# A change to a kernel

A Trainium2 kernel in raw Bass. Each change is traced through the code before it is run; then its result is given, and at the end why.

## The inputs

From the reference program:

~~~python
D_MODEL = 1024
BATCH = 1
SEQ = 512
DEPTH = 2
HEAD_DIM = 64
N_RET = 6
N_NSA = 6
N_KV = 2
HPG = N_NSA // N_KV
N_GM = 4
GM_DIM = 64
RET_W = N_RET * HEAD_DIM
NSA_W = N_NSA * HEAD_DIM
GM_W = N_GM * GM_DIM
MIX_W = RET_W + NSA_W + GM_W
RET_CHUNK = 128
CMP_LEN = 32
CMP_STRIDE = 16
SEL_BLOCK = 64
N_SEL = 16
WINDOW = 512
Q_BLOCK = 128
GM_CHUNK = 128
N_BUCKETS = 32
MAX_DISTANCE = 128
ROPE_THETA = 10000.0
D_FF = -(-8 * D_MODEL // (3 * 256)) * 256
SPLIT_SIZES = (RET_W, RET_W, RET_W, RET_W, NSA_W, 3 * 2 * N_KV * HEAD_DIM, 3 * N_NSA, 2 * GM_W)
IN_W = sum(SPLIT_SIZES)
EPS = 1e-6
BIG = 1e9
NEG = -1e30
GRID_W = 64
CTX_LEN = 256
N_MIXERS = 2
N_DN_LAYERS = (DEPTH + N_MIXERS - 1) // N_MIXERS
N_DA_LAYERS = DEPTH // N_MIXERS
DN_HEADS = 8
DN_DK = 128
DN_DV = 128
DN_CONV = 5
DN_CHUNK = 64
DA_HEADS = 8
DA_DIM = 64
DA_QBLOCK = 128
ROPE_BASE = 10000.0
FFN_HIDDEN = -(-(8 * D_MODEL) // (3 * 256)) * 256
DEEPNORM_ALPHA = (2.0 * DEPTH) ** 0.25
LN_EPS = 1e-5
def setup_inputs(seed=0):
    out = dict(first_inputs(seed))
    for name, value in second_inputs(seed + 1).items():
        if name != "x":
            out[name + "_2"] = value
    return out
def setup_inputs(seed=0):
    import zlib
    import numpy as np
    out = dict(_drawn_inputs(seed))
    spreads = {}
    factors = {'nsa_q_gain': 8.0,
     'nsa_k_gain': 8.0,
     'gm_b': 6.254,
     'ffn_norm': 2.891,
     'ada_b_2': 6.155,
     'dn_norm_g_2': 31.318,
     'da_lambda_2': 4.493,
     'da_subln_g_2': 30.404,
     'rel_bias': 2.91}
    for name, (base, spread) in spreads.items():
        noise = np.random.default_rng([zlib.crc32(name.encode()), seed]).standard_normal(out[name].shape)
        drawn = base * np.exp(spread * noise) if base else spread * noise
        out[name] = jnp.asarray(drawn.astype(out[name].dtype))
    for name, factor in factors.items():
        out[name] = (out[name] * factor).astype(out[name].dtype)
    return out
~~~

## The kernel

This version passes the check below. Parts that the changes do not touch are left out, as marked.

~~~python
import math
import numpy as np
import concourse.bass as bass
from concourse import mybir
from concourse.alu_op_type import AluOpType as ALU
F32 = mybir.dt.float32
F32R = mybir.dt.float32r
ACT = mybir.ActivationFunctionType
AX = mybir.AxisListType
P = 128
EPS = 1e-6
D = 1024
KT = D // P
# ... lines 14 to 16 left out
NT2 = (SEQ + CTX) // P
# ... lines 18 to 37 left out
HALF = 4
# ... lines 39 to 44 left out
N_SM = _at
# ... lines 46 to 53 left out
    out, at = {}, 0
# ... lines 55 to 58 left out
C2, N_C2 = table(("tri", 256), ("gmask", 256), ("imask", 256), ("b16", 64), ("corner16", 64), ("eye", 64), ("zero_eye", 64), ("norm_g", 128),
                  ("ln", 48))
DN, N_DN = table(("conv", 60), ("alog", 8), ("dt", 8))
N_WAB = 2 * 16
C3, N_C3 = table(("subln_column", 1))
C0 = {"ident": (0, 128), "ones": (128, 128)}
# ... lines 65 to 70 left out
class Arena:
    def __init__(self, tensor, start, end):
        self.tensor, self.at, self.end = tensor, start, end
    def take(self, *shape):
        n = int(np.prod(shape))
        start, self.at = self.at, self.at + n
        assert self.at <= self.end, (self.at, self.end)
        v = self.tensor[:, start:start + n]
        if len(shape) == 2:
            v = v.rearrange("p (a b) -> p a b", b=shape[1])
        elif len(shape) == 3:
            v = v.rearrange("p (a b c) -> p a b c", b=shape[1], c=shape[2])
        return v
class Chained:
    def __init__(self, eng, sem):
        self.eng, self.sem, self.n = eng, sem, 0
    def link(self, instruction):
        self.n += 1
        instruction.then_inc(self.sem, 1)
        self.eng.wait_ge(self.sem, self.n)
def cols(table, tile, name, *shape):
    at, n = table[name]
    v = tile[:, at:at + n]
    if len(shape) == 2:
        v = v.rearrange("p (a b) -> p a b", b=shape[1])
    return v
class Semaphores:
    def __init__(self, nc):
        sem = nc.alloc_semaphore
# ... lines 100 to 128 left out
        self.o_ps = sem("o_ps")
        self.combined_pool = sem("combined_pool")
        self.heads_copied = sem("heads_copied")
        self.mods_loaded = sem("mods_loaded")
        self.ov_ps = sem("ov_ps")
        self.ab_ps = sem("ab_ps")
        self.mods_ready = sem("mods_ready")
# ... lines 136 to 141 stand in the diff
        self.exps_ready = sem("exps_ready")
        self.pt_ready = sem("pt_ready")
        self.lam_exps_ready = sem("lam_exps_ready")
        self.lam_loaded = sem("lam_loaded")
        self.log_decay_ready = sem("log_decay_ready")
        self.qkv_silu = sem("qkv_silu")
        self.lam_sums_ready = sem("lam_sums_ready")
# ... lines 149 to 259 left out
def build(nc, T):
# ... lines 261 to 264 left out
    S = Semaphores(nc)
    k.S = S
    def place(name, n, dtype=F32):
# ... lines 268 to 278 left out
    with nc.sbuf_tensor("arena", [P, ARENA], F32) as arena:
        pass
    hidden_operands = place("hidden_operands", ARENA, F32R)
    k.arena_operands = hidden_operands
    k.psum = nc.alloc_psum_tensor("psum", [P, 8, 512], F32)
    k.ps = k.psum[:, :, :]
    k.ring, k.ring_lo, k.hi = [[v[:, PIECE * i:PIECE * (i + 1)] for i in range(n)]
                               for v, n in ((pieces_in, RING), (pieces_lo, RING), (pieces_hi, 2))]
    k.x = Arena(x_mem, 0, NT2 * D).take(NT2, D)
    k.xt_operands = xt_operands
    xr = Arena(xt_operands, 0, 2 * KT * NT2 * P)
    k.xTh, k.xTl = xr.take(KT, NT2 * P), xr.take(KT, NT2 * P)
    k.value = lambda v: bass.AP(xt_mem, v.offset, v.ap)
    k.hs = Arena(hidden_operands, 0, 4 * SEQ).take(4, SEQ).rearrange("p (a b) c -> p a b c", b=2)
    tiles = Arena(xt_operands, 0, 2 * KT * SEQ).take(16, SEQ)
    k.hs_ring = [(k.hs[:, i, 0], k.hs[:, i, 1]) for i in range(2)] + [(tiles[:, 2 * i], tiles[:, 2 * i + 1]) for i in range(8)]
    k.hs_short = Arena(hidden_operands, 0, 4 * SEQ).take(8, 2 * P).rearrange("p (a b) c -> p a b c", b=2)
    common = Arena(arena, ARENA - N_C0 - 256, ARENA)
    arena_end = common.at
    k.c0 = common.take(N_C0)
    k.ident = cols(C0, k.c0, "ident")
    k.ones = cols(C0, k.c0, "ones")
    k.small = common.take(256)
    k.x1 = k.x[:, 0:NT1, :]
    xr = Arena(xt_operands, 0, 2 * KT * SEQ)
    k.x1h, k.x1l = xr.take(KT, SEQ), xr.take(KT, SEQ)
    k.mix = Arena(xt_mem, xr.at, xr.at + NT1 * D).take(NT1, D)
    k.back_x = x_mem[:, NT1 * D:NT2 * D]
    k.back_xt = xt_mem[:, 0:2 * KT * SEQ]
    lasting = Arena(arena, arena_end - N_C1 - N_SM - N_NSA * (512 + NT1 * 32) - NT1 * 18 - 8, arena_end)
    work_end = lasting.at
    k.c1 = lasting.take(N_C1)
    k.sm = lasting.take(N_SM)
    k.bias = lasting.take(N_NSA, 512)
    k.biasc = lasting.take(N_NSA, NT1, 32)
    k.gates = lasting.take(NT1, 18)
    k.gains = lasting.take(8)
    a = Arena(arena, 0, work_end)
# ... lines 317 to 319 left out
    b = Arena(arena, 4 * SEQ, work_end)
    k.hid = b.take(FT, SEQ)
    k.silu = b.take(2, SEQ)
    k.hn = Arena(arena, 0, work_end).take(NT1, D)
# ... lines 324 to 335 left out
    k.st = lambda h, j: bt[:, 1280 * (h % 4) + (0, 512, 896, 1152)[j]:1280 * (h % 4) + (512, 896, 1152, 1280)[j]]
# ... lines 337 to 346 left out
    ada = Arena(xt_mem, 2 * KT * SEQ, 2 * KT * SEQ + NT1 * D)
# ... lines 348 to 436 left out
def take_split(k, pe, slot, n):
    pe.wait_ge(k.S.lo_ready, n + QUARTERS if n else 1)
    return k.hi[n % 2], k.ring_lo[slot[0] % RING]
# ... lines 440 to 450 left out
def spin_pe(k, pe, moving, bank, n):
    for _ in range(n):
        signal_later(k, pe.matmul(k.ps[:, bank, :], k.ident, moving, start=True, stop=True))
# ... lines 454 to 458 left out
def split_dve(k, e, n, with_lo=True):
    dve, S = e.eng, k.S
# ... lines 461 to 466 left out
    e.link(dve.tensor_copy(k.hi[n % 2], k.ring[i]))
# ... lines 468 to 470 left out
class FirstPiece:
# ... lines 472 to 478 left out
    def copy(self, q):
        k, e = self.k, self.e
        e.eng.tensor_copy(self.part(k.hi[0], q), self.part(k.ring[self.i], q)).then_inc(e.sem, 1)
        e.n += 1
    def quarter(self):
# ... lines 484 to 492 left out
        e.eng.tensor_tensor(self.part(k.ring_lo[self.i], q), self.part(k.ring[self.i], q),
                            self.part(k.hi[0], q).bitcast(F32), ALU.subtract).then_inc(k.S.lo_ready, 1)
# ... lines 495 to 498 left out
def split_lo_dve(k, e, n, i):
    e.eng.tensor_tensor(k.ring_lo[i], k.ring[i], k.hi[n % 2].bitcast(F32), ALU.subtract).then_inc(k.S.lo_ready, 1)
# ... lines 501 to 503 left out
    act, S, T = e.eng, k.S, k.T
# ... lines 505 to 524 left out
    dve, S = e.eng, k.S
# ... lines 526 to 532 left out
    S = k.S
# ... lines 534 to 538 left out
    S = k.S
# ... lines 540 to 543 left out
    S = k.S
# ... lines 545 to 547 left out
    S = k.S
# ... lines 549 to 554 left out
def flips_pe(k, pe, h):
    S = k.S
# ... lines 557 to 561 left out
    flip = cols(C1, k.c1, "flip")
    for i, (at, n) in enumerate(((0, 512), (512, 384))):
        last = pe.matmul(k.ps[:, flip_bank(h) + i, 0:n], flip, k.hankel[:, h, at:at + n], start=True, stop=True)
    last.then_inc(S.flip_ps, 1)
def flips_dve(k, dve, h):
    S = k.S
# ... lines 568 to 572 left out
        at = 415 - P * i
        ins = dve.tensor_copy(k.biasc[:, h, i, 0:N_CMP], flipped[:, at:at + 16 * (N_CMP - 1) + 1:16])
    ins.then_inc(S.flip_taken, 1)
class Turn:
# ... lines 577 to 582 left out
    def each(self):
        return [(n, kt, t0, slice(t0 * P, (t0 + m) * P)) for n, (kt, t0, m) in enumerate(self.jobs)]
class TurnPe:
# ... lines 586 to 588 left out
    def upto(self, count):
        ahead = len(self.turn.banks)
        while self.n < min(count, len(self.turn.jobs)):
# ... lines 592 to 598 left out
            for t in range(m):
                last = self.pe.transpose(self.turn.bank(self.k, self.n)[:, t * P:(t + 1) * P],
                                         self.src[:, t0 + t, kt * P:(kt + 1) * P], self.k.ident)
# ... lines 602 to 609 left out
    act, S = e.eng, k.S
# ... lines 611 to 616 left out
def turn_scaled_dve(k, e, dst, turn, scale=None, halfway=None, before={}):
    dve, S = e.eng, k.S
    for n, kt, t0, span in turn.each():
# ... lines 620 to 623 left out
        hi, lo = dst[0][:, kt, span].bitcast(F32), dst[1][:, kt, span]
        dve.wait_ge(S.x_hi_ready, n + 1)
        if scale:
            ins = dve.scalar_tensor_tensor(lo, turn.bank(k, n), scale(kt), hi, ALU.mult, ALU.subtract)
        else:
            ins = dve.tensor_tensor(lo, turn.bank(k, n), hi, ALU.subtract)
        ins.then_inc(S.x_lo_ready, 1)
def turn_shifted_act(k, e, dst, turn, scale, shift, before={}):
    act, S = e.eng, k.S
# ... lines 633 to 638 left out
def turn_shifted_dve(k, e, dst, turn, before={}):
    dve, S = e.eng, k.S
    def rest(n):
        _, kt, t0, span = turn.each()[n]
        lo = dst[1][:, kt, span]
        dve.wait_ge(S.x_hi_ready, n + 1)
        dve.tensor_tensor(lo, k.value(lo), dst[0][:, kt, span].bitcast(F32), ALU.subtract).then_inc(S.x_lo_ready, 1)
# ... lines 646 to 656 left out
    act, S = e.eng, k.S
# ... lines 658 to 667 left out
    dve, S = e.eng, k.S
# ... lines 669 to 672 left out
def norm_gain(k, name):
    return k.small[:, 240:248] if name == "attn_norm" and k.layer else cols(SM, k.sm, name)
def rms_act(k, e, name, turn):
    act, S = e.eng, k.S
# ... lines 677 to 682 left out
def rms_dve(k, e, name, turn, before={}):
    dve, S = e.eng, k.S
# ... lines 685 to 689 left out
    pe, S = e.eng, k.S
# ... lines 691 to 726 left out
        at = NG_AT + 2 * NG * kt
        for part, x in enumerate((k.x1h, k.x1l)):
# ... lines 729 to 736 left out
        last = pe.transpose(k.ps[:, 5, 2 * NG * t:2 * NG * (t + 1)], k.tmp[0:2 * NG, t * P:(t + 1) * P],
                            k.ident[0:2 * NG, 0:2 * NG])
# ... lines 739 to 742 left out
    act, S = e.eng, k.S
# ... lines 744 to 762 left out
def in_t_dve(k, e, _):
    dve, S = e.eng, k.S
# ... lines 765 to 775 left out
    hi, raw = gate_columns(k.hi[0]), gate_columns(k.ring[piece])
# ... lines 777 to 799 left out
def in_tok_pe(k, e, slot):
    pe, S = e.eng, k.S
    nn = len(NORM_GROUPS)
    def statistics(n):
# ... lines 804 to 806 left out
        pe.matmul(k.ps[:, n % 4, :], cols(C1, k.c1, "blk"), k.tmpv(n), start=True, stop=True).then_inc(S.stat_done, 1)
    for c in range(3):
        for part in range(2):
# ... lines 810 to 829 left out
    act, S = e.eng, k.S
# ... lines 831 to 848 left out
        out, ps = k.tok[:, t, c, :], k.ps[:, 4 + n % 4, :]
# ... lines 850 to 857 left out
    dve, S = e.eng, k.S
# ... lines 859 to 882 left out
    S = k.S
# ... lines 884 to 898 left out
    S = k.S
# ... lines 900 to 906 left out
    S = k.S
# ... lines 908 to 913 left out
        last = pe.matmul(k.ps[0:N_CMP, 7, 64 + 64 * g:128 + 64 * g], k.hidc[0:64, 2 + g, 0:N_CMP], w2v[0:64, :],
                         start=True, stop=True)
# ... lines 916 to 922 left out
    S = k.S
# ... lines 924 to 938 left out
    S = k.S
# ... lines 940 to 957 left out
    S = k.S
# ... lines 959 to 980 left out
def retention_pe(k, e, slot):
    pe, S = e.eng, k.S
# ... lines 983 to 991 left out
    def values(p):
# ... lines 993 to 999 left out
        for j in range(NT1):
            for g in range(2):
                h = 2 * p + g
                last = pe.matmul(k.ps[64 * g:64 * g + 64, ret_bank(p), j * P:SEQ], k.tok[:, j, 0, 64 * h:64 * h + 64],
                                 k.st(h, j), start=j == 0, stop=j == NT1 - 1)
        last.then_inc(S.heads_ps, 1)
    def turned_back(p):
        pe.wait_ge(S.heads_copied, p + 1)
        for t in range(NT1):
            last = pe.transpose(k.ps[:, ret_bank(p), P * t:P * t + P], k.ret_turned(p)[:, P * t:P * t + P], k.ident)
# ... lines 1010 to 1026 left out
    act, S = e.eng, k.S
# ... lines 1028 to 1035 left out
def retention_dve(k, e, _):
    dve, S = e.eng, k.S
    decay = cols(C1, k.c1, "decay", 6, 512)
    def decays(p):
        for n, (j, g) in enumerate(RET_SCORES):
# ... lines 1041 to 1045 left out
            dve.tensor_tensor(k.st(h, j), ret_scores(k, j, g), decay[:, h, 0:m], ALU.mult).then_inc(S.st_ready, 1)
# ... lines 1047 to 1069 left out
def retention_scaled_dve(k, dve, e):
    dve.wait_ge(k.S.ostd_ready, 1)
    e.link(dve.reciprocal(k.small[:, 200:224], k.small[:, 176:200]))
    for p in range(RET_PAIRS):
        o = k.mix[:, :, RET_AT + P * p:RET_AT + P * p + P].rearrange("p t (g d) -> p t g d", d=64)
        factor = k.small[:, 200 + 8 * p:208 + 8 * p].rearrange("p (t g) -> p t g", g=2)
        dve.tensor_tensor(o, o, factor.unsqueeze(3).broadcast_to([P, NT1, 2, 64]), ALU.mult).then_inc(k.S.head_scaled, 1)
# ... lines 1077 to 1082 left out
def nsa_pe(k, e, slot, behind_scores):
    pe, S = e.eng, k.S
    def scores(s):
        hp, i, br = PAIRS[s]
        for g in range(2):
            rows = slice(64 * g, 64 * g + 64)
# ... lines 1089 to 1093 left out
    def turn(v):
        nk = pair_keys(v)
        for g in range(2):
# ... lines 1097 to 1099 left out
            for j in range(0, nk, P):
                m = min(P, nk - j)
                last = pe.transpose(k.ps[0:m, 4 + g, j:j + P], k.pexp(v, g)[:, j:j + m], k.ident)
# ... lines 1103 to 1132 left out
    act, S = e.eng, k.S
# ... lines 1134 to 1153 left out
def nsa_dve(k, e, behind_biased):
    dve, S = e.eng, k.S
# ... lines 1156 to 1165 left out
    for s in range(N_PAIRS + 4):
# ... lines 1167 to 1192 left out
        if ends:
# ... lines 1194 to 1196 left out
            dve.tensor_tensor(k.ovs(b), bank[:, :, 0:HD], w.unsqueeze(2).broadcast_to([P, 6, HD]),
                              ALU.mult).then_inc(S.ov_taken, 1)
def nsa_pool(k, e, _=None):
    pool, S = e.eng, k.S
# ... lines 1201 to 1214 left out
def rows_pe(k, e, slot, xT, nt, chunks, turn=None):
    pe, S = e.eng, k.S
    def product(c, part, t, i, w):
        return product3(k, pe, k.ps[:, (c * nt + t) % 8, :], pair(xT, 4 * part + i, slice(t * P, (t + 1) * P)),
                        pair(w, slice(512 * i, 512 * i + 512)), part == 0 and i == 0, part == 1 and i == 3)
    ahead = NT1 if turn else nt
    for c in range(chunks):
        for part in range(2):
# ... lines 1223 to 1225 left out
            if c == 0 and part == 0:
                for i in range(4):
# ... lines 1228 to 1230 left out
                    for t in range(ahead):
                        product(c, part, t, i, w)
            for t in range(ahead if c == 0 and part == 0 else 0, nt):
# ... lines 1234 to 1239 left out
                for i in range(4):
                    if turn and c == 0 and t % 4 == 0:
                        turn.need(4 * part + i, t)
                    last = product(c, part, t, i, w)
# ... lines 1244 to 1254 left out
    S = k.S
# ... lines 1256 to 1267 left out
    dve, S = e.eng, k.S
# ... lines 1269 to 1274 left out
def ffn_pe(k, e, slot, xT, hs, nt, between=None, late=None, turn=None):
    pe, S = e.eng, k.S
    def down(w, c, f, t):
# ... lines 1278 to 1285 left out
        last = product3(k, pe, k.ps[:, 4 * (1 - c) + t, :], pair(hs[j % len(hs)], slice(t * P, (t + 1) * P)),
                        pair(w, slice(512 * (f % 4), 512 * (f % 4) + 512)), f == 0, f == FT - 1)
        if f == FT - 1:
            last.then_inc(S.mm_done, 1)
    for f in range(FT):
# ... lines 1291 to 1293 left out
        for half in range(2):
            for kt in range(KT):
# ... lines 1296 to 1300 left out
                last = product3(k, pe, k.ps[:, 2 * (f % 2) + half, 0:nt * P], pair(w, slice(c, c + P)), pair(xT, kt),
# ... lines 1302 to 1306 left out
    for c, part in [(c, part) for c in range(2) for part in range(6)][:-2]:
# ... lines 1308 to 1318 left out
    for t, part in ((0, 4), (1, 4), (0, 5), (1, 5), (2, 4), (2, 5), (3, 4), (3, 5)):
# ... lines 1320 to 1327 left out
    act, S = e.eng, k.S
# ... lines 1329 to 1350 left out
def ffn_dve(k, e, silu, hid, hs, nt, finish, between=None, late=None, turn=None, normed=False):
    dve, S = e.eng, k.S
    def low(j):
        hi, lo = hs[j % len(hs)]
        dve.wait_ge(S.hs_hi_ready, j + 1)
        dve.tensor_tensor(lo, hid[:, j % FT, :], hi.bitcast(F32), ALU.subtract).then_inc(S.hs_ready, 1)
# ... lines 1357 to 1399 left out
    S = k.S
    buffer = n % 2 if n < len(ADA_AT) else 0
    before = n - 2 if n < len(ADA_AT) else n - 1
# ... lines 1403 to 1408 left out
    S = k.S
# ... lines 1410 to 1423 left out
    S = k.S
# ... lines 1425 to 1431 left out
def ada_turn_pe(k, pe, group, bank):
    S = k.S
# ... lines 1434 to 1436 left out
    for blk in range(4):
        last = pe.transpose(k.ps[:, bank, P * blk:P * blk + P], k.ada_out[:, group, P * blk:P * blk + P], k.ident)
    last.then_inc(S.ada_tr, 1)
def ada_take_dve(k, dve, group):
    S = k.S
# ... lines 1442 to 1446 left out
    S = k.S
# ... lines 1448 to 1452 left out
    pe, S = e.eng, k.S
# ... lines 1454 to 1473 left out
    act, S, T = e.eng, k.S, k.T
# ... lines 1475 to 1484 left out
    act, S, T = e.eng, k.S, k.T
# ... lines 1486 to 1536 left out
            lambda before: rms_dve(k, e, "ffn_norm", FFN1_TURN, before))
    squares_dve(k, e)
def place2(k, arena, arena_end, x_mem):
    lasting = Arena(arena, arena_end - 4 * D - 24 * KT - 1024 - N_C2, arena_end)
    work_end = lasting.at
    k.gt = lasting.take(4, D)
    k.hs_first = Arena(k.arena_operands, work_end, work_end + 2 * D).take(2, NT2 * P)
# ... lines 1544 to 1550 stand in the diff
    k.kc_, k.vc_ = a.take(NT2, HALF, P), a.take(NT2, HALF, P)
    k.oacc = a.take(NT2, HALF, P)
    k.dn = a.take(N_DN)
    k.stat = a.take(12, NT2 * 8)
    k.state = [a.take(HALF, P) for _ in range(2)]
    k.gate_inputs = a.take(NT2, N_WAB)
    k.norm_product = a.take(NT2, HEADS)
    k.wab = k.hs[:, 1, 1, :].rearrange("p (k c) -> p k c", c=2 * N_WAB)
    left = a.at
    b = Arena(x_mem, 0, NT2 * D)
# ... lines 1561 to 1563 left out
    b2 = Arena(arena, left, without_gates)
# ... lines 1565 to 1567 left out
    b = Arena(x_mem, 0, NT2 * D)
    b2 = Arena(arena, left, without_gates)
    b3 = Arena(k.hi_values, 0, 2 * PIECE)
    k.buf = [{}, {}]
    for d in range(2):
        for n in "t qg x0 x1 rr kd vn tb low".split():
            room = b if b.at + 512 <= b.end else b2 if b2.at + 512 <= b2.end else b3
            k.buf[d][n] = room.take(HALF, P)
        for n in "l1 l2".split():
            room = b if b.at + 512 <= b.end else b2 if b2.at + 512 <= b2.end else b3
            k.buf[d][n] = room.take(2, HALF, 64)
        k.buf[d]["l4"] = k.buf[d]["l1"]
    for d in range(2):
        room = b if b.at + 256 <= b.end else b2 if b2.at + 256 <= b2.end else b3
        k.buf[d]["wy"] = room.take(2, HALF, 32)
        for n in "z0 y1".split():
            room = b if b.at + 128 <= b.end else b2 if b2.at + 128 <= b2.end else b3
            k.buf[d][n] = room.take(HALF, 32)
        for n in "l8 lv xc w2 y2".split():
# ... lines 1587 to 1590 left out
            k.buf[d][n] = room.take(HALF, 64)
    a = Arena(arena, 0, work_end)
# ... lines 1593 to 1596 left out
    k.lnrow_at = [Arena(arena, at, at + 2 * D).take(2, D) for at in (FT * NT2 * P - 2 * D, 2 * HEADS * SEQ + 4 * D, 14 * D)]
    a = Arena(arena, 4 * SEQ, work_end)
    k.hid2 = a.take(FT, SEQ)
    k.silu2 = a.take(2, SEQ)
    k.hid_all = Arena(arena, 0, work_end).take(FT, NT2 * P)
    k.hs_all = Arena(k.xt_operands, 0, 2 * KT * NT2 * P).take(HS_ALL * 2, NT2 * P).rearrange("p (a b) c -> p a b c", b=2)
    a = Arena(arena, 0, work_end)
# ... lines 1604 to 1634 left out
def modt_act(k, e, layer, which, nt, before={}):
    turn_shifted_act(k, e, k.both(nt), FFN_TURN[nt], mod_scale(k, layer, which), mod_shift(k, layer, which), before)
def modt_dve(k, e, nt, before={}):
# ... lines 1638 to 1642 left out
def norms_in_mods_dve(k, dve, e):
    S = k.S
    dve.wait_ge(S.mods_loaded, 16)
    e.link(scales_raised_dve(k, dve, 1))
    ln = cols(C2, k.c2, "ln").rearrange("p (n w a) -> p n w a", n=3, w=2)
    part = k.small[:, 224:224 + 2 * KT].rearrange("p (a b) -> p a b", b=2)
    for n, (layer, which) in enumerate(NORMED):
        shift, scale = k.modcol[:, layer, 3 * which, :, :], k.modcol[:, layer, 3 * which + 1, :, :]
        e.link(dve.tensor_tensor(part, scale, ln[:, n, 1, :].unsqueeze(2).broadcast_to([P, KT, 2]), ALU.mult))
        e.link(dve.tensor_tensor(shift, shift, part, ALU.add))
        e.link(dve.tensor_tensor(scale, scale, ln[:, n, 0, :].unsqueeze(2).broadcast_to([P, KT, 2]), ALU.mult))
# ... lines 1654 to 1664 left out
def park_act(k, e):
    act, S, T = e.eng, k.S, k.T
    def constants():
        act.dma_start(k.wab_raw, T["wab"]).then_inc(S.loaded, 16)
        act.dma_start(k.c2, T["c2"]).then_inc(S.loaded, 16)
# ... lines 1670 to 1674 left out
    modt_act(k, e, 0, 0, NT2, before={4: [constants]})
    act.wait_ge(S.loaded, 48)
G_, BETA, PRE, TOT, EPRE, ETOT, NBE, EKD, NBETA, TA, TB, TC = range(12)
def st_(k, i):
    return k.stat[:, i, :].rearrange("p (t c) -> p t c", c=8)
N_QKV = 3 * HALF
# ... lines 1681 to 1683 left out
def head_columns_pe(k, pe, slot, n, segs, turn=None, between=None):
    S = k.S
# ... lines 1686 to 1689 left out
    for s, (at, m, _) in enumerate(segs):
        for kt in range(KT):
# ... lines 1692 to 1696 left out
            last = product3(k, pe, k.ps[:, 2 * (n % 2) + s, 0:m], pair(k.w, slice(col, col + P)),
                            pair((k.xTh, k.xTl), kt, slice(at, at + m)), kt == 0, kt == KT - 1)
# ... lines 1699 to 1705 left out
    for s, (at, m, _) in enumerate(SEGS):
# ... lines 1707 to 1711 left out
def gate_turns_pe(k, pe):
    pe.wait_ge(k.S.tok_taken, 1)
    for t in range(NT2):
        last = pe.transpose(k.ps[:, 6, 2 * N_WAB * t:2 * N_WAB * (t + 1)], k.ab[0:2 * N_WAB, t * P:(t + 1) * P],
                            k.ident[0:2 * N_WAB, 0:2 * N_WAB])
    last.then_inc(k.S.ab_ps, 1)
def decay_sums_pe(k, pe):
    pe.wait_ge(k.S.log_decay_ready, 1)
    g = st_(k, G_)
    for d in range(2):
        pe.matmul(k.ps[:, 7, 24 * d:24 * d + 24], cols(C2, k.c2, "tri", 2, P)[:, d, :], g[:, :, 4 * d:4 * d + 4],
# ... lines 1723 to 1725 left out
    S = k.S
# ... lines 1727 to 1730 left out
        last = pe.matmul(qkv_sums(k, v)[:, t:t + 1], k.sqr[v % 2][:, t * P:(t + 1) * P], k.ones[:, 0:1],
                         start=True, stop=True)
    last.then_inc(S.stat_done, 1)
def head_turned_pe(k, pe, v):
    S = k.S
    pe.wait_ge(S.qkv_silu, v + 1)
    if v >= 5:
        pe.wait_ge(S.tr_taken_act, first_turns(k) + v - 4)
    for t in range(NT2):
        last = pe.transpose(k.ps[:, 6 + t // 4, (t % 4) * P:(t % 4) * P + P], qkv_dst(k, v)[:, t * P:(t + 1) * P], k.ident)
# ... lines 1741 to 1746 stand in the diff
    for n in range(N_QKV + 2):
        if n == N_QKV:
            pe.wait_ge(k.S.mm_taken, N_QKV - 1)
        if n < N_QKV:
            head_columns_pe(k, pe, slot, n, SEGS, turn,
                            between=(lambda: squares_summed_pe(k, pe, n - 2)) if 2 <= n < 10 else None)
        if n == 1 and k.half == 0:
            pe.wait_ge(k.S.tr_taken_act, 2 * KT)
            gate_products_pe(k, pe)
        if n == 2 and k.half == 0:
# ... lines 1757 to 1762 stand in the diff
            head_turned_pe(k, pe, n - 2)
    spin_pe(k, pe, k.c2[:, 0:512], 0, 2)
def qkv_sums(k, v):
    return k.ps[:, 4 + v % 2, 448:448 + NT2]
def qkv_factors(k, v):
    return k.small[:, 128 + NT2 * v:128 + NT2 * (v + 1)]
def group_factors(k, g):
    return k.small[:, 128 + HALF * NT2 * g:128 + HALF * NT2 * (g + 1)]
def by_tile(v):
    return v.rearrange("p (h t) -> p t h", t=NT2)
def log_norms(k):
    return k.small[:, 176:176 + HALF * NT2]
def inverse_norms(k):
    return k.small[:, 200:200 + HALF * NT2]
def gate_values_act(k, act, e):
    S = k.S
    act.wait_ge(S.neg_abs_ready, 1)
    e.link(act.activation(k.stat[:, TB, :], k.stat[:, TB, :], ACT.Exp))
    act.activation(k.stat[:, TB, :], k.stat[:, TB, :], ACT.Ln, bias=k.ones[:, 0:1]).then_inc(S.softplus_ready, 1)
    act.activation(st_(k, BETA), k.gate_inputs[:, :, 16 * k.half + 8:16 * k.half + 16],
                   ACT.Sigmoid).then_inc(S.softplus_ready, 1)
def decay_factors_act(k, act):
    S = k.S
    act.wait_ge(S.prefix_ready, 1)
    act.activation(k.stat[:, EPRE, :], k.stat[:, PRE, :], ACT.Exp)
    act.activation(k.stat[:, ETOT, :], k.stat[:, TOT, :], ACT.Exp)
    act.activation(k.stat[:, EKD, :], k.stat[:, TA, :], ACT.Exp).then_inc(S.exps_ready, 1)
def qkv_act(k, e, _):
    act, S = e.eng, k.S
    if k.half == 0:
        park_act(k, e)
    e.link(act.activation(k.small[:, 0:8], cols(DN, k.dn, "alog"), ACT.Exp))
    act.wait_ge(S.padding_ready, 2)
    taps = cols(DN, k.dn, "conv", 12, 5)
    for n in range(N_QKV + 2):
        if 1 <= n <= N_QKV:
# ... lines 1799 to 1808 left out
        if n < N_QKV:
# ... lines 1810 to 1833 left out
        if n == N_QKV:
# ... lines 1835 to 1837 left out
def gate_weights_dve(k, dve, e):
    hi, lo = k.wab[:, :, 0:N_WAB], k.wab[:, :, N_WAB:2 * N_WAB]
    e.link(dve.tensor_copy(hi, k.wab_raw))
    dve.tensor_tensor(lo, k.wab_raw, hi.bitcast(F32), ALU.subtract).then_inc(k.S.hs_ready, 1)
def gate_inputs_dve(k, dve, e):
    S = k.S
# ... lines 1844 to 1847 left out
    dt = cols(DN, k.dn, "dt").unsqueeze(1).broadcast_to([P, NT2, 8])
    e.link(dve.tensor_tensor(st_(k, TA), k.gate_inputs[:, :, 16 * k.half:16 * k.half + 8], dt, ALU.add))
    e.link(dve.tensor_scalar(k.stat[:, TC, :], k.stat[:, TA, :], -1.0, None, ALU.mult))
    dve.tensor_tensor(k.stat[:, TB, :], k.stat[:, TC, :], k.stat[:, TA, :], ALU.min).then_inc(S.neg_abs_ready, 1)
def log_decay_dve(k, dve, e):
    S = k.S
    dve.wait_ge(S.softplus_ready, 1)
    e.link(dve.scalar_tensor_tensor(k.stat[:, TC, :], k.stat[:, TA, :], 0.0, k.stat[:, TB, :], ALU.max, ALU.add))
    e.link(dve.tensor_scalar(k.stat[:, TC, :], k.stat[:, TC, :], -1.0, None, ALU.mult))
    dve.tensor_tensor(st_(k, G_), st_(k, TC), k.small[:, 0:8].unsqueeze(1).broadcast_to([P, NT2, 8]),
                      ALU.mult).then_inc(S.log_decay_ready, 1)
def decay_sums_dve(k, dve, e):
    S = k.S
    dve.wait_ge(S.decay_ps, 1)
    for d in range(2):
        dve.tensor_copy(st_(k, PRE)[:, :, 4 * d:4 * d + 4], k.ps[:, 7, 24 * d:24 * d + 24].rearrange("p (t c) -> p t c", c=4))
    e.link(dve.tensor_copy(k.stat[:, TOT, :], k.ps[:, 7, 48:96]))
def norms_folded_dve(k, dve, e):
    S = k.S
    queries, keys = group_factors(k, 0), group_factors(k, 1)
    dve.tensor_tensor(k.norm_product[:, :, HALF * k.half:HALF * k.half + HALF], by_tile(queries), by_tile(keys), ALU.mult)
    e.link(dve.reciprocal(inverse_norms(k), keys))
    dve.wait_ge(S.softplus_ready, 2)
    for d in range(2):
        half = slice(4 * d, 4 * d + 4)
        dve.scalar_tensor_tensor(st_(k, NBETA)[:, :, half], st_(k, BETA)[:, :, half], -1.0, by_tile(inverse_norms(k)),
                                 ALU.mult, ALU.mult)
    dve.wait_ge(S.nstd_ready, 1)
    for d in range(2):
        half = slice(4 * d, 4 * d + 4)
        ins = dve.scalar_tensor_tensor(st_(k, PRE)[:, :, half], by_tile(log_norms(k)), 0.5, st_(k, PRE)[:, :, half],
                                       ALU.mult, ALU.add)
    e.link(ins)
    dve.tensor_tensor(k.stat[:, TA, :], k.stat[:, TOT, :], k.stat[:, PRE, :], ALU.subtract).then_inc(S.prefix_ready, 1)
def qkv_dve(k, e, _):
    dve, S = e.eng, k.S
# ... lines 1884 to 1887 left out
        dve.wait_ge(S.loaded, 16 * 3)
        gate_weights_dve(k, dve, e)
    first.rest()
    dve.wait_ge(S.x_parked, 16)
    for i in range(2):
        for at, end in ((0, 2), (514, 518), (774, 776)):
            dve.memset(k.raw[i][:, at:end], 0.0)
# ... lines 1895 to 1900 stand in the diff
        if n == 5:
            decay_sums_dve(k, dve, e)
        if 3 <= n <= 10:
            v = n - 3
            dve.wait_ge(S.stat_done, v + 1)
            dve.tensor_scalar(qkv_factors(k, v), qkv_sums(k, v), EPS, None, ALU.add).then_inc(S.head_ms_ready, 1)
        dve.wait_ge(S.mm_taken, n + 1)
# ... lines 1908 to 1911 left out
                e.link(ins)
        ins.then_inc(S.convolved, 1)
        if n == 2:
            gate_inputs_dve(k, dve, e)
        if n == 3:
            log_decay_dve(k, dve, e)
        if n == 6 and k.half == 0:
# ... lines 1919 to 1924 stand in the diff
CHUNKS = ((4, 5, 0, 1, 2, 3), (5, 4, 3, 2, 1, 0))
def order(text):
    return [(w.rstrip("'")[:-2], int(w.rstrip("'")[-1]), w.count("'")) for w in text.split()]
ORDERS = {
    "pe": order("a3.0' x4.0' a1.1' x8.0' ks.1' wy.0' x2.1' a2.1' qk.1' xx0.0' a3.1' z0.0' x4.1' y1.0' o1.1' x8.1' "
      "xx1.0' gb.0 wy.1' w2.0' y2.0' gb.1 xx0.1' xx2.0' z0.1' y1.1' vn.0' xx1.1' o1.0' w2.1' y2.1' o2.0' "
      "xx2.1' su.0' vn.1' kk.0 o2.1' qk.0 kk.1 ul.0 su.1' a1.0 ks.0 a2.0 x2.0 ul.1 "),
    "dve": order("diff.0 wya.1' diff.1 v2a.0' v2a.1' t1.0' t2.0' s2.0' low0.0 low.0 qg.0 ulm.0 t2.1' low0.1 lvm.0 "
# ... lines 1933 to 1938 left out
    at = {}
# ... lines 1940 to 1949 left out
TAKEN = dict(gb="diff", kk="low0", qk="qg", ul="lvm", a1="l2c", x2="x2a", a2="l4c", x4="x4a", a3="l8c", x8="x8a", wy="wya", xx0="xf", z0="z0c", y1="y1c", xx1="v1c", w2="w2c", y2="y2c", xx2="v2a", ks="r1", vn="vnc", o1="t1", o2="t2", su="s2")
# ... lines 1951 to 1953 left out
    place, last = {}, {}
# ... lines 1955 to 1962 left out
PLACE = rings()
class Steps:
# ... lines 1965 to 1980 left out
    def done(self, instruction):
        instruction.then_inc(self.events[self.name], 1)
def runs(s):
    return 0 <= s < N_STEPS
def bank(k, name, s, d):
    return k.ps[:, PLACE[name, s, d][0], :].rearrange("p (h c) -> p h c", c=P)
def small(k, name, s, d):
    return k.ps[:, PLACE[name, s, d][0], 0:128].rearrange("p (h c) -> p h c", c=32)
def small2(k, name, s, d):
    return k.ps[:, PLACE[name, s, d][0], 0:256].rearrange("p (a h c) -> p a h c", a=2, c=32)
def middle2(k, name, s, d):
    return bank(k, name, s, d).rearrange("p h (x c) -> p (h x c)", c=64).rearrange("p (a h c) -> p a h c", a=2, c=64)
def middle(k, name, s, d):
    return k.ps[:, PLACE[name, s, d][0], 0:256].rearrange("p (h c) -> p h c", c=64)
BLOCKS = tuple(slice(32 * n, 32 * n + 32) for n in range(4))
PAIRED = (slice(0, 64), slice(64, P))
def inner(r):
    return slice(r.start % 64, r.start % 64 + 32)
def halves(d):
    return (slice(0, 64), slice(64, P)) if d == 0 else (slice(64, P), slice(0, 64))
def quarters(d):
    return tuple((BLOCKS[n + d], BLOCKS[n + 1 - d]) for n in (0, 2))
def x_of(k, s, d):
    return k.buf[d][f"x{s % 2}"]
def low_of(k, s, d):
    return k.buf[d]["low"]
# ... lines 2007 to 2013 stand in the diff
        if before:
            st.seen(TAKEN[before[0]], *before[1:])
        elif name in IN_BLOCKS:
            pe.wait_ge(k.S.padding_ready, 1)
        st.begin(name, s, d, needs)
    def product(s, d, name, lhs, rhs, *needs):
        if not runs(s):
            return
        ready(s, d, name, needs)
        for h in range(HALF):
            out = bank(k, name, s, d)[:, h, :]
            if rhs is None:
                last = pe.transpose(out, lhs(s, d, h), k.ident)
            else:
                last = pe.matmul(out, lhs(s, d, h), rhs(s, d, h), start=True, stop=True)
        st.done(last)
    def blocks(out, lhs, rhs, tiles=BLOCKS):
        for h in range(HALF):
# ... lines 2032 to 2034 left out
    def within(d, name):
        return lambda h, r: k.buf[d][name][r, h, inner(r)]
    def of(d, name, a=None):
        return lambda h, r: k.buf[d][name][r, h, :] if a is None else k.buf[d][name][r, a, h, :]
    def x(s, d, h):
        return x_of(k, s, d)[:, h, :]
    def b(name):
# ... lines 2042 to 2053 stand in the diff
        product(s, d, "qk", chunk(k.kT), chunk(k.qT))
    def ul(s, d):
        if not runs(s):
            return
        ready(s, d, "ul", ("low",))
        low, out = low_of(k, s, d), middle2(k, "ul", s, d)
        for h in range(HALF):
            for r in PAIRED:
                pe.matmul(out[r, 0, h, :], low[r, h, r], eye[r, :], start=True, stop=True)
        for r in PAIRED:
            last = pe.matmul(out[r, 1, :, :], eye[r, :], low[r, :, r], start=True, stop=True)
        st.done(last)
    def square(s, d, name, src, *needs):
        if not runs(s):
            return
        ready(s, d, name, needs)
        out = middle2(k, name, s, d)
        blocks(out[:, 1, :, :], of(d, src, 0), of(d, src, 1), PAIRED)
        st.done(blocks(out[:, 0, :, :], of(d, src, 1), of(d, src, 0), PAIRED))
# ... lines 2073 to 2076 left out
    def single(s, d, name, lhs, rhs, *needs):
        if not runs(s):
            return
        ready(s, d, name, needs)
        st.done(blocks(middle(k, name, s, d), lhs, rhs, PAIRED))
# ... lines 2082 to 2089 left out
    def wy(s, d):
        if not runs(s):
            return
        ready(s, d, "wy", ("x8a",))
        out = small2(k, "wy", s, d)
        blocks(out[:, 0, :, :], within(d, "xc"), lambda h, r: eye[r, inner(r)])
        st.done(blocks(out[:, 1, :, :], within(d, "lv"), within(d, "xc")))
    def xx0(s, d):
        if not runs(s):
            return
        ready(s, d, "xx0", ("wya",))
        for h in range(HALF):
# ... lines 2102 to 2104 left out
        st.done(last)
    def z0(s, d):
        if not runs(s):
            return
        ready(s, d, "z0", ())
        st.done(blocks(small(k, "z0", s, d), of(d, "wy", 1), of(d, "wy", 0)))
    def y1(s, d):
        if not runs(s):
            return
        ready(s, d, "y1", ("xf",))
        low, x = low_of(k, s, d), x_of(k, s, d)
        for h in range(HALF):
# ... lines 2117 to 2119 left out
        st.done(last)
    def xx1(s, d):
        if not runs(s):
            return
        ready(s, d, "xx1", ("y1c",))
        for h in range(HALF):
# ... lines 2126 to 2128 left out
        st.done(last)
    def corner(s, d, name, lhs, rhs, *needs):
        if not runs(s):
            return
        ready(s, d, name, needs)
        rows, _ = halves(d)
        for h in range(HALF):
            last = pe.matmul(middle(k, name, s, d)[rows, h, :], lhs(h), rhs(h), start=True, stop=True)
        st.done(last)
    def w2(s, d):
        rows, _ = halves(d)
        corner(s, d, "w2", lambda h: x_of(k, s, d)[rows, h, rows], lambda h: k.ident[rows, rows], "v1c")
    def y2(s, d):
        rows, others = halves(d)
        corner(s, d, "y2", lambda h: low_of(k, s, d)[others, h, rows], lambda h: x_of(k, s, d)[others, h, others])
    def xx2(s, d):
        rows, _ = halves(d)
        corner(s, d, "xx2", lambda h: k.buf[d]["w2"][rows, h, :], lambda h: k.buf[d]["y2"][rows, h, :], "y2c")
    def ks(s, d):
        product(s, d, "ks", chunk(k.kT), state, "-s2")
    def vn(s, d):
        product(s, d, "vn", x, b("rr"), "v2a")
    def o1(s, d):
        product(s, d, "o1", chunk(k.qT), state, "-s2")
    def o2(s, d):
        product(s, d, "o2", b("qg"), b("vn"), "vnc")
    def su(s, d):
        product(s, d, "su", b("kd"), b("vn"), "kd")
    for t in range(N_STEPS + 1):
        a3(t - 1, 0); x4(t - 1, 0); a1(t - 1, 1); x8(t - 1, 0); ks(t - 1, 1); wy(t - 1, 0); x2(t - 1, 1)
        a2(t - 1, 1); qk(t - 1, 1); xx0(t - 1, 0); a3(t - 1, 1); z0(t - 1, 0); x4(t - 1, 1); y1(t - 1, 0)
        o1(t - 1, 1); x8(t - 1, 1); xx1(t - 1, 0); gb(t, 0); wy(t - 1, 1); w2(t - 1, 0); y2(t - 1, 0); gb(t, 1)
# ... lines 2161 to 2164 left out
def scan_act(k, e, _):
    act = e.eng
    st = Steps(k, act, "act")
    act.dma_start(k.dn, k.T["dn"][1:3][bass.ds(k.half, 1)].rearrange("a p n -> (a p) n")).then_inc(k.S.loaded, 16)
    def apply(s, d, name, dst, src, func, scale, *needs):
        if not runs(s):
            return
        st.begin(name, s, d, needs)
        st.done(act.activation(k.buf[d][dst], src, func, scale=scale))
    def copy(s, d, name, dst, src, *needs):
        if runs(s):
# ... lines 2176 to 2180 left out
    def copy2(s, d, name, dst, src, *needs):
        if runs(s):
            apply(s, d, name, dst, middle2(k, src, s, d), ACT.Copy, 1.0, *needs)
    def copy1(s, d, name, dst, src, *needs):
        if runs(s):
# ... lines 2186 to 2190 left out
    def l8c(s, d):
        if runs(s):
            apply(s, d, "l8c", "l8", middle(k, "a3", s, d), ACT.Copy, 1.0, "a3")
    def xf(s, d):
        if runs(s):
            st.begin("xf", s, d, ("xx0",))
            st.done(act.activation(x_of(k, s, d), bank(k, "xx0", s, d), ACT.Copy))
    def z0c(s, d):
        copy1(s, d, "z0c", "z0", "z0", "z0")
    def y1c(s, d):
        if runs(s):
            st.begin("y1c", s, d, ("y1",))
            for rows, _ in quarters(d):
                last = act.activation(k.buf[d]["y1"][rows, :, :], small(k, "y1", s, d)[rows, :, :], ACT.Copy)
            st.done(last)
    def v1c(s, d):
        if runs(s):
            st.begin("v1c", s, d, ("xx1",))
            for rows, others in quarters(d):
                last = act.activation(x_of(k, s, d)[rows, :, others], small(k, "xx1", s, d)[rows, :, :], ACT.Copy)
            st.done(last)
    def half_copy(s, d, name, src, *needs):
        if runs(s):
            rows, _ = halves(d)
            st.begin(name, s, d, needs)
            st.done(act.activation(k.buf[d][src][rows, :, :], middle(k, src, s, d)[rows, :, :], ACT.Copy))
# ... lines 2217 to 2227 left out
    for d in range(2):
        st.seen("oa", N_STEPS - 1, d)
# ... lines 2230 to 2232 left out
def heads(v):
    return v.unsqueeze(1).broadcast_to([P, HALF, P])
def step_column(k, i, s, d):
    return st_(k, i)[:, CHUNKS[d][s], 4 * d:4 * d + 4].unsqueeze(2).broadcast_to([P, HALF, P])
def scan_dve(k, e, _):
    dve = e.eng
    st = Steps(k, dve, "dve")
# ... lines 2240 to 2242 left out
    def tt(s, d, name, dst, a, b, op, *needs):
        if not runs(s):
            return
        st.begin(name, s, d, needs)
        st.done(dve.tensor_tensor(dst, a, b, op))
    def ps(name, s, d):
        return bank(k, name, s, d) if runs(s) else None
    def col(i, s, d):
        return step_column(k, i, s, d) if runs(s) else None
    def diff(s, d):
        tt(s, d, "diff", k.buf[d]["t"], ps("gb", s, d), col(PRE, s, d), ALU.subtract, "gb")
# ... lines 2254 to 2261 left out
    def ulm(s, d):
        if runs(s):
            mask = cols(C2, k.c2, "b16").unsqueeze(1).broadcast_to([P, 2 * HALF, 64])
            tt(s, d, "ulm", k.buf[d]["l1"].rearrange("p a h c -> p (a h) c"),
               middle2(k, "ul", s, d).rearrange("p a h c -> p (a h) c"), mask, ALU.mult, "ul")
    def lvm(s, d):
        if runs(s):
            mask = cols(C2, k.c2, "corner16").unsqueeze(1).broadcast_to([P, HALF, 64])
            tt(s, d, "lvm", k.buf[d]["lv"], middle2(k, "ul", s, d)[:, 1, :, :], mask, ALU.mult, "ulm")
    def grow(s, d, name, src, *needs):
        if runs(s):
# ... lines 2273 to 2280 left out
    def wya(s, d):
        if runs(s):
            plus = cols(C2, k.c2, "zero_eye", 2, 32).unsqueeze(2).broadcast_to([P, 2, HALF, 32])
            tt(s, d, "wya", k.buf[d]["wy"], small2(k, "wy", s, d), plus, ALU.add, "wy")
    def v2a(s, d):
        if runs(s):
            rows, others = halves(d)
            st.begin("v2a", s, d, ("xx2",))
            st.done(dve.tensor_copy(x_of(k, s, d)[rows, :, others], middle(k, "xx2", s, d)[rows, :, :]))
# ... lines 2290 to 2306 left out
def scan_pool(k, e, _):
    pool = e.eng
    st = Steps(k, pool, "pool")
    imask = cols(C2, k.c2, "imask", 2, P)
    gmask = cols(C2, k.c2, "gmask", 2, P)
    e.link(pool.memset(k.oacc, 0.0))
    def tt(s, d, name, dst, a, b, op, *needs):
        if not runs(s):
            return
        st.begin(name, s, d, needs)
        st.done(pool.tensor_tensor(dst, a, b, op))
    def chunk(v, s, d):
        return v[:, CHUNKS[d][s], :, :] if runs(s) else None
    def col(i, s, d):
        return step_column(k, i, s, d) if runs(s) else None
# ... lines 2322 to 2326 left out
    def x1(s, d):
        tt(s, d, "x1", k.buf[d]["xc"], k.buf[d]["l1"][:, 0, :, :], cols(C2, k.c2, "eye").unsqueeze(1).broadcast_to([P, HALF, 64]),
# ... lines 2329 to 2335 left out
    def oa(s, d):
        if runs(s):
            st.seen("oa", s - 1, 1 - d)
# ... lines 2339 to 2344 left out
    act, S = e.eng, k.S
# ... lines 2346 to 2351 left out
def head_norm_dve(k, e, mix, nt, sq, gain, floors, split=()):
    dve, S = e.eng, k.S
# ... lines 2354 to 2365 left out
    for t in range(nt):
        o = mix[:, t, :].rearrange("p (h c) -> p h c", c=P)
        e.link(dve.tensor_tensor(o, o, k.small[:, 8 * t:8 * t + 8].unsqueeze(2).broadcast_to([P, 8, P]), ALU.mult))
        e.link(dve.tensor_tensor(o, o, gain.unsqueeze(1).broadcast_to([P, 8, P]), ALU.mult))
# ... lines 2370 to 2372 left out
    act, S, T = e.eng, k.S, k.T
# ... lines 2374 to 2384 left out
def z_dve(k, e, _):
    dve, S = e.eng, k.S
    FirstPiece(k, e).rest()
    split_dve(k, e, 1)
    head_norm_dve(k, e, k.omix, NT2, k.osq2, cols(C2, k.c2, "norm_g"),
# ... lines 2390 to 2395 left out
def proj_pe(k, e, slot, arg):
# ... lines 2397 to 2401 left out
    spin_pe(k, e.eng, k.c2[:, 0:512], 4 if nt > NT1 else 0, 5)
def subln_column(k, src):
    return (lambda kt: cols(C3, k.c3, "subln_column")) if src == "a" else None
# ... lines 2405 to 2408 left out
def proj_dve(k, e, arg):
    src, nt = arg
    first = FirstPiece(k, e)
    before = {q: [first.quarter] for q in range(QUARTERS)}
    if src == "a":
        def scaled(h):
            def step():
                o = k.amix[:, :, P * h:P * h + P]
                rstd = k.small[:, 0:8 * NT1].rearrange("p (t h) -> p t h", h=8)[:, :, h]
                e.eng.tensor_tensor(o, o, rstd.unsqueeze(2).broadcast_to([P, NT1, P]), ALU.mult).then_inc(k.S.head_scaled, 1)
            return step
        before = {0: [scaled(0), scaled(1), first.quarter], 1: [scaled(2), first.quarter], 2: [scaled(3), first.quarter],
                  3: [scaled(4), scaled(5), scaled(6), scaled(7), first.quarter]}
# ... lines 2422 to 2429 left out
    dve, S = e.eng, k.S
# ... lines 2431 to 2454 left out
    dve, S = e.eng, k.S
# ... lines 2456 to 2462 left out
    act, S = e.eng, k.S
    act.wait_ge(S.var_ready, 1)
    act.activation(k.small[:, 120:120 + nt], k.small[:, 112:112 + nt], ACT.Sqrt).then_inc(S.dev_ready, 1)
def normed_act(k, e, index, nt, rows):
    act, S = e.eng, k.S
# ... lines 2468 to 2470 left out
    act.dma_start(rows, k.T["ln"][index:index + 1].broadcast_to([P, 2, D])).then_inc(S.rows_loaded, 16)
def normed_dve(k, e, nt):
    dve, S = e.eng, k.S
# ... lines 2474 to 2477 left out
    pool, S = e.eng, k.S
# ... lines 2479 to 2483 left out
    S, x = k.S, k.x[:, t, :]
# ... lines 2485 to 2491 left out
    act, S = e.eng, k.S
# ... lines 2493 to 2500 left out
def last_dve(k, e, n):
    dve, S = e.eng, k.S
    c, t = divmod(n, NT1)
    half = slice(512 * c, 512 * c + 512)
# ... lines 2505 to 2517 left out
    e.link(dve.scalar_tensor_tensor(x, x, k.small[:, 80 + 2 * t:81 + 2 * t], k.last_rows[:, 0, :], ALU.subtract, ALU.mult))
# ... lines 2519 to 2522 left out
def ffn3_pe(k, e, slot, _):
    spin_pe(k, e.eng, k.c2[:, 0:512], 3, 2)
    ffn_pe(k, e, slot, k.both(NT1), k.hs_ring, NT1, turn=normed_turn_pe(k, e.eng, NT1))
def ffn3_act(k, e, _):
    normed_act(k, e, 2, NT1, k.lnrow_at[2])
    modt_act(k, e, 1, 1, NT1)
    e.eng.dma_start(k.last_rows, k.T["ln"][3:4].broadcast_to([P, 2, D])).then_inc(k.S.loaded, 16)
# ... lines 2530 to 2550 left out
def ffn_all_pe(k, e, slot, _):
    pe, S = e.eng, k.S
    xT = k.both(NT2)
    spin_pe(k, pe, k.c2[:, 0:512], 3, 2)
    turn = normed_turn_pe(k, pe, NT2)
    for f in range(FT):
# ... lines 2557 to 2559 left out
        for half in range(2):
            for s, (at, m) in enumerate(ALL_SEGS):
                for kt in range(KT):
# ... lines 2563 to 2567 left out
                    last = product3(k, pe, k.ps[:, 4 * (f % 2) + 2 * half + s, 0:m], pair(w, slice(c, c + P)),
                                    pair(xT, kt, slice(at, at + m)), kt == 0, kt == KT - 1)
        piece_used(k, slot)
        last.then_inc(S.gate_ps, 1)
    def down(w, c, part, i, t):
# ... lines 2573 to 2580 left out
        last = product3(k, pe, k.ps[:, bank, :],
                        pair(hs_whole(k, j), slice(t * P, (t + 1) * P)),
                        pair(w, slice(512 * i, 512 * i + 512)), f == 0, f == FT - 1)
# ... lines 2584 to 2586 left out
        for part in range(6):
# ... lines 2588 to 2603 left out
    act, S = e.eng, k.S
# ... lines 2605 to 2623 left out
def ffn_all_dve(k, e, _):
    dve, S = e.eng, k.S
# ... lines 2626 to 2629 left out
    def low(j):
        dve.wait_ge(S.hs_hi_ready, j + 1)
        hi, lo = hs_whole(k, j)
        dve.tensor_tensor(lo, k.hid_all[:, j % FT, :], hi.bitcast(F32), ALU.subtract).then_inc(S.hs_ready, 1)
# ... lines 2634 to 2659 left out
    pe, S = e.eng, k.S
# ... lines 2661 to 2669 left out
        for part in range(2):
# ... lines 2671 to 2692 left out
def dap_act(k, e, _):
    act, S, T = e.eng, k.S, k.T
# ... lines 2695 to 2698 left out
    act.dma_start(k.lamt[:, 0:128].rearrange("p (a b) -> p a b", b=64), T["lam"][0:1].broadcast_to([P, 2, 64])).then_inc(S.lam_loaded, 16)
    act.dma_start(k.rb.rearrange("p (a b) -> p a b", b=64)[:, 0:2, :], T["lam"][1:2].broadcast_to([P, 2, 64])).then_inc(S.lam_loaded, 16)
# ... lines 2701 to 2725 left out
    dve, S = e.eng, k.S
# ... lines 2727 to 2756 left out
    pe, S = e.eng, k.S
# ... lines 2758 to 2764 left out
        for at, m, _ in SEGS:
# ... lines 2766 to 2805 left out
    act, S = e.eng, k.S
# ... lines 2807 to 2811 left out
        at = HALF_KEYS * part
# ... lines 2813 to 2829 left out
    dve, S = e.eng, k.S
    n = len(AUNITS)
    def lowest(u, c):
        at = 2 * u + c
# ... lines 2834 to 2862 left out
    part = 1.0 - LAMBDA_INIT
# ... lines 2864 to 2869 left out
    pool, S = e.eng, k.S
# ... lines 2871 to 2952 left out
        at, n = C1[name]
# ... lines 2954 to 2979 left out
        def put(name, a, rows=P):
# ... lines 2981 to 2988 left out
        at = SM["w2k"][0]
# ... lines 2990 to 3028 left out
def gate_weights(w):
    pick = [4 * D + 16 * m + 8 * d + HALF * half + h for half in range(2) for m in range(2) for d in range(2) for h in range(HALF)]
# ... lines 3031 to 3087 left out
~~~

## The check

Each version is built for the chip and then run in the instruction-level simulator with its race detector on. The run must end, and the outputs must be finite and agree with the reference within bounds. A version can fail by a data race, a semaphore race, a deadlock, NaN or inf, wrong values, a read of memory that it has not written, or a refusal by the build. The simulator fills memory that was never written with NaN and refuses most reads of bytes that still belong to an earlier tile.

## Change 1, to the kernel above

~~~diff
--- before.py
+++ after.py
@@ -136,6 +136,7 @@
         self.ab_done = sem("ab_done")
         self.softplus_ready = sem("softplus_ready")
         self.prefix_ready = sem("prefix_ready")
+        self.prefix_turned = sem("prefix_turned")
         self.convolved = sem("convolved")
         self.decay_ps = sem("decay_ps")
         self.neg_abs_ready = sem("neg_abs_ready")
@@ -1544,7 +1545,10 @@
     without_gates = lasting.at
     k.mod_all = lasting.take(DEPTH * 96)
     k.modcol = k.mod_all.rearrange("p (l w a b) -> p l w a b", l=DEPTH, w=6, b=2)
+    rt_at = lasting.at
     k.rt = lasting.take(2, 512)
+    rows = Arena(k.arena_operands, rt_at, rt_at + 1024)
+    k.prefix_rows, k.pick = rows.take(512), rows.take(512)[:, 0:2 * NT2]
     k.c2 = lasting.take(N_C2)
     a = Arena(arena, 0, without_gates)
     k.qT, k.kT = a.take(HALF, NT2 * P), a.take(HALF, NT2 * P)
@@ -1741,6 +1745,24 @@
     last.then_inc(S.tr_done, 1)
 def first_turns(k):
     return 2 * KT if k.half == 0 else 0
+ROW_PARTS = (slice(0, 2 * NT2), slice(64, 64 + 2 * NT2))
+ROWS_END = 64 + 2 * NT2
+def prefixes_turned_pe(k, pe):
+    pe.wait_ge(k.S.prefix_ready, 1)
+    for part in ROW_PARTS:
+        for h in range(HALF):
+            last = pe.matmul(k.ps[part, 4, h * P:(h + 1) * P],
+                             k.stat[:, PRE, :].rearrange("p (a h) -> p a h", h=HALF)[:, :, h], k.ident, start=True, stop=True)
+    last.then_inc(k.S.prefix_turned, 1)
+def prefix_pick_dve(k, dve, e):
+    dve.memset(k.prefix_rows, 0.0)
+    e.link(dve.tensor_copy(k.pick, cols(C2, k.c2, "eye")[:, 0:2 * NT2]))
+def prefix_rows_dve(k, dve, e):
+    dve.wait_ge(k.S.prefix_turned, 1)
+    hi, lo = [k.prefix_rows[part, :] for part in ROW_PARTS]
+    dve.tensor_copy(hi, k.ps[ROW_PARTS[0], 4, :])
+    e.link(dve.tensor_copy(lo, k.ps[ROW_PARTS[1], 4, :]))
+    e.link(dve.tensor_tensor(lo, k.ps[ROW_PARTS[1], 4, :], lo.bitcast(F32), ALU.subtract))
 def qkv_pe(k, e, slot, _):
     pe = e.eng
     turn = modt_turn_pe(k, pe, NT2) if k.half == 0 else None
@@ -1757,6 +1779,8 @@
             gate_turns_pe(k, pe)
         if n == 4:
             decay_sums_pe(k, pe)
+        if n == N_QKV:
+            prefixes_turned_pe(k, pe)
         if n == N_QKV + 1:
             spin_pe(k, pe, k.c2[:, 0:512], 0, 5)
         if n >= 6:
@@ -1895,6 +1919,7 @@
         dve.memset(k.conv[i][:, 512:516], 0.0).then_inc(S.padding_ready, 1)
     taps = cols(DN, k.dn, "conv", 12, 5)
     split_dve(k, e, 1)
+    prefix_pick_dve(k, dve, e)
     for n in range(N_QKV):
         if n % 2 == 0 and 2 <= n < N_QKV - 2:
             split_dve(k, e, n // 2 + 1)
@@ -1919,6 +1944,7 @@
             norms_in_mods_dve(k, dve, e)
         if n == 10:
             norms_folded_dve(k, dve, e)
+    prefix_rows_dve(k, dve, e)
     dve.wait_ge(S.exps_ready, 1)
     dve.tensor_tensor(k.stat[:, NBE, :], k.stat[:, NBETA, :], k.stat[:, EPRE, :], ALU.mult)
 N_STEPS = NT2
@@ -2007,7 +2033,6 @@
 def scan_pe(k, e, slot, _):
     pe = e.eng
     st = Steps(k, pe, "pe")
-    prefix = st_(k, PRE)
     eye = cols(C2, k.c2, "eye")
     def ready(s, d, name, needs):
         before = PLACE[name, s, d][1]
@@ -2042,12 +2067,15 @@
         return lambda s, d, h: k.buf[d][name][:, h, :]
     def chunk(v):
         return lambda s, d, h: v[:, h, CHUNKS[d][s] * P:(CHUNKS[d][s] + 1) * P]
-    def prefixes(s, d, h):
-        return prefix[:, CHUNKS[d][s], 4 * d + h:4 * d + h + 1].broadcast_to([P, P])
     def state(s, d, h):
         return k.state[d][:, h, :]
     def gb(s, d):
-        product(s, d, "gb", prefixes, None)
+        if not runs(s):
+            return
+        ready(s, d, "gb", ())
+        at = 2 * CHUNKS[d][s] + d
+        st.done(pe.matmul(k.ps[:, PLACE["gb", s, d][0], :], k.pick[0:ROWS_END, at:at + 1].broadcast_to([ROWS_END, P]),
+                          k.prefix_rows[0:ROWS_END, :], start=True, stop=True))
     def kk(s, d):
         product(s, d, "kk", chunk(k.kT), chunk(k.kT))
     def qk(s, d):
~~~

### Trace

1. Hunks in order.
   - `Semaphores` gains `prefix_turned`.
   - `place2` notes `rt_at` and puts `prefix_rows` [P,512] and `pick` [P,12], both F32R, over `k.rt`.
   - New helpers: `prefixes_turned_pe` (PSUM bank 4, partitions 0:12 and 64:76), `prefix_pick_dve`, `prefix_rows_dve`.
   - `qkv_pe` calls the turn at n == 12.
   - `qkv_dve` calls the pick before its loop and the rows after it.
   - `scan_pe` drops `prefix` and `prefixes`. `gb` becomes one F32R matmul with K = 76, M = 128, N = 512.

2. Space. `lasting` starts at `arena_end - 4 * D - 24 * KT - 1024 - N_C2`. The takes are 4096, 192, 1024 and N_C2, which fit exactly. The new `rows` arena spans `rt_at` to `rt_at + 1024` and takes 512 + 512, so nothing grows. `hs_first` is also addressed in `arena_operands` with arena coordinates, so the offset convention matches.

3. Who else owns these bytes? `b2` ends at `without_gates`, below `mod_all`, so no scan buffer reaches `rt`. `gt` and `hs_first` lie elsewhere, and `c2` begins after `rt`. Could `rt` hold loaded data that must survive the scan? No printed line loads or reads `k.rt`; the loads in `dap_act` are partly left out. `park_act` prints `wab` and `c2`, with three transfers of 16 meeting `loaded` 48. The hidden lines could matter, but no printed line shows a loss.

4. Index mapping. NT2 = (512 + 256) / 128 = 6. `stat[:, PRE, :]` has 48 columns, column 8t + 4d + h. Rearranged as `(a h)` with h = 4, a = 2t + d, giving 12 rows. The matmul `lhsT = [P,12]`, step 4, against `k.ident` gives out[a, p] = PRE[p, a, h] in columns 128h..128h+127. In `gb`, `at = 2 * CHUNKS[d][s] + d`. First trip d = 0: chunk 4, at = 8. Middle trip s = 2, d = 1: chunk 3, at = 7. Last trip s = 5, d = 1: chunk 0, at = 1. The maximum is 11, inside `pick`'s 12 columns.

5. Does the pick select both parts? `eye` is 64 wide and is used as `eye[r, :]` for both `PAIRED` halves, and as `eye[r, inner(r)]` for the four blocks. So row p holds a one at column p % 64. Column `at` then has ones at rows `at` and 64 + `at`, and row 64 + `at` lies below ROWS_END = 76. The result is out[i, 128h + j] = hi + lo of chunk prefix j. The old transpose of a broadcast column gave the same layout: every row i holding prefix[j].

6. Are all 76 rows written? `dve.memset(k.prefix_rows, 0.0)` covers all 128 partitions, so rows 12 to 63 are zero. Rows 0:12 and 64:76 are overwritten later. `pick` is copied on all partitions from `c2`. In half 0 DVE has passed `dve.wait_ge(S.loaded, 16 * 3)`, and `park_act` awaits the same 48. In half 1 `c2` is still resident. No unwritten row meets the matmul.

7. Precision. `hi` is the F32R-rounded value at rows 0:12. Rows 64:76 first receive the same rounded value, then `ps - lo.bitcast(F32)`, the residual. Both PSUM parts come from the same fp32 product, so hi + residual restores nearly all fp32 bits. The two copies are followed by `e.link` before the subtraction reads `lo`. The Trainium skill warns that same-engine read-after-write needs a semaphore, and this link supplies it. The in-place output has the same address and pattern as its input. The diagonal of `diff` may no longer be exactly zero, but only by a tiny residual ahead of an exponential.

8. Operand legality. The subtraction has one PSUM input and one SBUF input, both starting at partition 64. The PE outputs start at partitions 0 and 64, both legal column tiles. The `gb` output is 512 fp32, exactly one bank. `pick` broadcasts by step 0 in the free dimension; the removed transpose broadcast its operand too. `prefix_rows` is written only as F32R, by memset, copy and subtraction. Is a memset of an F32R view accepted? The value is zero, exact under any rounding. The Trainium skill does not say that this dtype is barred, so some build risk remains.

9. Bank 4 in `qkv_pe`. `qkv_sums` uses bank 4 + v % 2, so the last bank-4 user is v = 6, written at n = 8 and read by DVE at n = 9. `prefix_ready` is raised on DVE in `norms_folded_dve` at n = 10, later on that engine's strict FIFO. PE writes bank 4 only after that wait. Head products use banks 0 to 3, `head_turned_pe` banks 6 and 7, the spins bank 0. DVE then waits for `prefix_turned`, carried by the last of the eight matmuls; the Trainium skill states matmuls complete in program order. Each matmul uses `start=True` and nothing accumulates across them, so cleared bits do no harm.

10. Is PRE final when PE reads it? The last PRE update is linked, then the TA subtraction raises `prefix_ready`. Afterwards ACT only reads PRE and DVE writes NBE. No write races the read.

11. Can the new waits form a cycle? PE at n = 12 waits for `prefix_ready`. DVE raises it at n = 10 and needs `mm_taken` 11, `stat_done` 8 and `nstd_ready`. PE has issued products to n = 11 and sums to v = 7 by then. Could `nstd_ready` depend on a transpose that PE issues after its new wait, that of v = 10? ACT must give `nstd_ready` before `convolved` 12 exists, because DVE reaches n = 11 only afterwards. The v = 10 transpose itself needs ACT's silu of v = 10. The exact ACT lines are left out, but printed dependencies close no loop. DVE's new wait sits after its loop, when all `convolved` increments are issued, so ACT and PE can proceed to n = 12.

12. Scan side and reuse. Old `gb` had no needs and read PRE, written in the previous stage. The final NBE write carries no printed semaphore either, so the scan's ordering against it must rest on the stage boundary, whose code is left out. The new rows finish earlier than NBE on the same engine, and their last write is linked, so they are covered at least as well. Half 1's memset follows half 0's scan across a boundary of the same kind. `prefix_turned` is awaited at 1 in both halves like `prefix_ready`; the clearing code is left out. `gb` keeps `ready` and one `st.done`, so the event count per step stays the same.

13. Weighing. The index mapping, zero fill, split and bank reuse all close. The riskiest new access is DVE's read and PE's write of bank 4, closed by `pe.wait_ge(k.S.prefix_ready, 1)` and `dve.wait_ge(k.S.prefix_turned, 1)`. What remains are unseen uses of `k.rt` and builder acceptance of the F32R memset, neither shown to fail. The forecast is a pass.

Verdict before the run: it passes the check (chance of passing: 77 in 100).

### Result

The version was refused by the build.

~~~text
AssertionError: memset: ap has dtype dt.float32r, which MEMSET cannot write (the compiler back end fails NEFF generation with NCC_IXCG864, an ISA check); memset a float32 bitcast of the access pattern instead, ap.bitcast(dt.float32), which fills it with the constant's float32 bits (a float32r matmul truncates the low 12 mantissa bits of whatever the tile holds)
  line 409, in _: second_dve(k, e)
  line 2929, in second_dve: f(k, e, arg)
  line 1922, in qkv_dve: prefix_pick_dve(k, dve, e)
  line 1758, in prefix_pick_dve: dve.memset(k.prefix_rows, 0.0)
~~~

## Trying a fix

Step 8 raised this risk: `prefix_pick_dve`'s `dve.memset(k.prefix_rows, 0.0)`, line 1758, writes through a `float32r` view from `k.arena_operands`, which MEMSET refuses. A float32 bitcast fills the same bytes; zero survives the matmul's 12-bit truncation. Printed padding memsets name `raw` and `conv`, whose declarations are left out; those built before change 1.

~~~diff
--- before.py
+++ after.py
@@ -1756,5 +1756,5 @@
     last.then_inc(k.S.prefix_turned, 1)
 def prefix_pick_dve(k, dve, e):
-    dve.memset(k.prefix_rows, 0.0)
+    dve.memset(k.prefix_rows.bitcast(F32), 0.0)
     e.link(dve.tensor_copy(k.pick, cols(C2, k.c2, "eye")[:, 0:2 * NT2]))
 def prefix_rows_dve(k, dve, e):
~~~

The memset now has a float32 output over the same 128 partitions and 512 columns, so the refused dtype is gone and rows 12 to 63 still hold zero. No space, wait or count changes. The refusal came before DVE's part of the scan was built and before any simulation, so the broadcast `pick` operand, left-out uses of `k.rt` and the stage boundary remain untested in the simulator; these keep the forecast below certainty. Chance of passing: 77 in 100.

The patched version passed the check.

The run confirms the one-line repair: the whole version now builds and agrees with the reference, though it was not run on a chip. The patch cures the fault, adds no wait and gives up no part of the change; the same bytes get the same zeros through a legal dtype. The code shows no other place to mend: `raw` and `conv` passed the same build before. How the left-out lines use `k.rt` remains unread. The traceback places the refusal in `qkv_dve`, before DVE's part of the scan; whether PE's part had been built by then is not printed.

## Why change 1 failed

The deciding rule comes from the build's message: MEMSET has no float32r output, whatever the constant. The ban is on that instruction, not on the view: `gate_weights_dve` fills the F32R `hi` and `lo` of `k.wab` by `tensor_copy` and `tensor_tensor`, and builds. Before the change, `gb` transposed columns of `k.stat` directly, so there were no F32R rows to zero and no memset of them.

On a chip. The build refuses this version, so no program exists and nothing reaches a chip.

The trace in hindsight. Step 8 went wrong. It put the right question, "Is a memset of an F32R view accepted?", then answered with the value: "The value is zero, exact under any rounding". Whether an instruction may write a dtype does not depend on the constant. Steps 8 and 13 carried the point as a leftover risk, while step 13 ranked bank 4 as the riskiest access and forecast a pass.

The printed code gave a warning. `pool.memset(k.oacc, 0.0)` writes a float32 view of `arena`, and the targets `raw` and `conv`, whose declarations are left out, had already built. No printed memset of an F32R view vouched for the new line.

Step 6 also took the zero fill as settled before its legality was, and step 13 wrongly counted "zero fill" among the points that "all close". The indexing, bank 4 and wait arguments are not contradicted: the patched version keeps those lines and passes.

To carry over. When a change adds a memset, find the dtype of the access pattern it is given, by tracing the view back to the tensor it is cut from and through any bitcast. MEMSET refuses a float32r access pattern whatever the constant; a memset of the same bytes can go through a float32 bitcast.
